# A change to a kernel

A Trainium2 kernel in raw Bass. Each change is traced through the code before it is run; then its result is given, and at the end why.

## The inputs

From the reference program:

~~~python
D_MODEL = 1024
BATCH = 1
SEQ = 256
DEPTH = 2
HEAD_DIM = 64
Q_BLOCK = 128
ROPE_THETA = 10000.0
NORM_EPS = 1e-6
A_HEADS = 8
A_KV_HEADS = 2
IDX_HEADS = 4
IDX_DIM = 64
DSA_TOPK = 256
B_HEADS = 8
B_KV_HEADS = 2
SWA_WINDOW = 128
C_HEADS = 8
C_KV_HEADS = 2
CMP_STRIDE = 16
CMP_LEN = 2 * CMP_STRIDE
CMP_HIDDEN = 128
SLC_BLOCK = 64
SLC_TOPN = 16
NSA_WINDOW = 512
D_HEADS = 8
Q_LORA = 256
KV_LORA = 128
NOPE_DIM = 64
ROPE_DIM = 32
V_DIM = 64
N_EVEN = (DEPTH + 1) // 2
N_ODD = DEPTH // 2
AB_SPLITS = (A_HEADS * HEAD_DIM, A_KV_HEADS * HEAD_DIM, A_KV_HEADS * HEAD_DIM, IDX_HEADS * IDX_DIM, IDX_DIM, IDX_HEADS, A_HEADS * HEAD_DIM, B_HEADS * HEAD_DIM, B_KV_HEADS * HEAD_DIM, B_KV_HEADS * HEAD_DIM, B_HEADS * HEAD_DIM)
AB_COLS = sum(AB_SPLITS)
AB_WIDTH = (A_HEADS + B_HEADS) * HEAD_DIM
CD_SPLITS = (C_HEADS * HEAD_DIM,) + (C_KV_HEADS * HEAD_DIM,) * 6 + (C_HEADS * 3, C_HEADS * HEAD_DIM, Q_LORA, KV_LORA, ROPE_DIM, D_HEADS * V_DIM)
DEPTH_2 = 1
N_MOD = 6
def setup_inputs(seed=0):
    out = dict(first_inputs(seed))
    for name, value in second_inputs(seed + 1).items():
        if name != "x":
            out[name + "_2"] = value
    return out
def setup_inputs(seed=0):
    import zlib
    import numpy as np
    out = dict(_drawn_inputs(seed))
    spreads = {}
    factors = {'a_qk_norm': 8.0,
     'a_kidx_norm': 3.982,
     'b_qk_norm': 8.0,
     'b_sinks': 64.0,
     'cd_norm': 4.69,
     'c_q_norm': 8.0,
     'c_k_norm': 8.0,
     'c_cmp_pe': 4.367,
     'd_q_lat_norm': 8.0,
     'd_kv_lat_norm': 7.853,
     'd_nope_norm': 8.0,
     'd_rope_norm': 8.0,
     'norm1_g_2': 40.739,
     'lambda_q1_2': 8.0,
     'lambda_k1_2': 8.0,
     'lambda_q2_2': 3.318,
     'lambda_k2_2': 8.0,
     'subln_g_2': 200.0,
     'pool_scale_2': 4.389,
     'norm2_g_2': 24.718,
     'b_router_group_2': 44.443,
     'b_router_expert_2': 48.363,
     'final_g_2': 25.505}
    for name, (base, spread) in spreads.items():
        noise = np.random.default_rng([zlib.crc32(name.encode()), seed]).standard_normal(out[name].shape)
        drawn = base * np.exp(spread * noise) if base else spread * noise
        out[name] = jnp.asarray(drawn.astype(out[name].dtype))
    for name, factor in factors.items():
        out[name] = (out[name] * factor).astype(out[name].dtype)
    return out
~~~

## The kernel

This version passes the check below. Parts that the changes do not touch are left out, as marked.

~~~python
import math
from contextlib import ExitStack
import numpy as np
import concourse.bass as bass
from concourse import mybir
P = 128
D = 1024
SEQ = 256
NT = SEQ // P
KD = D // P
HD = 64
NEG = -1.0e30
REMOVED = -3.0e38
EPS = 1e-6
TOPK_ROUNDS = min(256, SEQ // 4) // 8
N_CMP = SEQ // 16 - 1
NE = 32
FC = 4
CAP = 32
QUADS = NE // 4
# ... lines 21 to 36 left out
    at, out = 0, {}
# ... lines 38 to 43 left out
CONST_SIZES = [("ident", P), ("cos64", NT * 64), ("sin64", NT * 64), ("cos32", NT * 32), ("sin32", NT * 32),
               ("ccos", 64), ("csin", 64), ("cosE", NT * 16), ("sinE", NT * 16), ("causal", P), ("band", P),
               ("cmpmask", NT * 16), ("rank", 8), ("fold", 64), ("before", P), ("iota", CAP)]
# ... lines 47 to 51 left out
    at, out = 0, {}
# ... lines 53 to 58 left out
UNITS = ([("B", g, t) for t in range(NT) for g in range(2)] + [("A", g, t) for t in range(NT) for g in range(2)],
         [("S", g, t) for t in range(NT) for g in range(2)] + [("W", g, t) for t in range(NT) for g in range(2)],
         [("D", g, t) for t in range(NT) for g in range(2)],
# ... lines 62 to 64 left out
def build(nc, x, ab_w, ab_out_w, cd_w, cmp_w1, cmp_w2, uq_w, ukv_w, cd_out_w, ada_w, ada_b, in_w, pool_mt, pool_w,
# ... lines 66 to 69 left out
    with ctx:
        def sb(name, shape, dt=F32):
            return ctx.enter_context(nc.sbuf_tensor(name, shape, dt))
# ... lines 73 to 88 left out
        def upto(name, n):
            return sem(name), before_stage.get(name, 0) + n
        def sem(name):
            name = stage_of.get(name, name)
            if name not in made:
                made[name] = ctx.enter_context(nc.semaphore("s_" + name))
            return made[name]
        ring = [sb(f"ring{i}", [P, SLOT]) for i in range(SLOTS)]
        X = sb("X", [P, NT, D])
        hT = sb("hT", [P, KD, SEQ])
        Y = sb("Y", [P, NT, AB_N])
        MOD = sb("MOD", [P, 6, D])
# ... lines 101 to 108 left out
        st = sb("st", [P, 64])
        st2 = sb("st2", [P, 64])
# ... lines 111 to 130 left out
        WT = sb("WT", [P, NT, NE])
        banks = ctx.enter_context(nc.psum_tensor("banks", [P, 8, 512], F32))
        bank = [banks[:, i, :] for i in range(8)]
        MK = sb("MK", [P, NT, NE])
        PM = sb("PM", [P, NT, NE])
        crowd = sb("crowd", [P, 1], mybir.dt.int32)
        zerob = sb("zerob", [P, 512], BF16)
        extra = sb("extra", [P, D])
        def const(name, rows=P):
            a, n = CO[name]
            return C[0:rows, a:a + n]
        def small(name, rows=P):
            a, n = SM[name]
            return SMB[0:rows, a:a + n]
        ident = const("ident")
        scrA = PB[:, :, :].rearrange("p a n -> p (a n)")
        scrB = PTB[:, :, :, :].rearrange("p a b n -> p (a b n)")
        mod_flat = MOD[:, :, :].rearrange("p a n -> p (a n)")
        Dk = mod_flat[:, 3584:5120].rearrange("p (t n) -> p t n", t=NT)
        Dv = mod_flat[:, 5120:6144].rearrange("p (t n) -> p t n", t=NT)
        vc_own = scrB[:, 512:1024]
        yacc = [Y[:, t, D:2 * D] for t in range(NT)]
        hid, sig = [QT[:, 4 * i:4 * i + 4, :] for i in range(2)]
        def ada_part(c):
            return QT[:, 13:15, :] if c < 7 else hT[:, 6:8, :]
        qt_flat = QT[:, :, :].rearrange("p a n -> p (a n)")
        def part(a, n, k=1):
            return qt_flat[:, a:a + n].rearrange("p (k n) -> p k n", k=k)
        XG = part(0, 1024, KD)
        GX = part(1024, 1024)[:, 0, :]
        SIG = qt_flat[64:128, 2048:2304]
        HID = qt_flat[0:64, 2304:2560]
        HG = qt_flat[:, 2560:2688]
        ones = qt_flat[:, 2688:2816]
        YE = qt_flat[:, 2816:3840]
# ... lines 166 to 171 stand in the diff
        def add_cols(tag, w, total, k=KD):
            for c in range(-(-total // 512)):
                n = min(512, total - 512 * c)
                chunks.append((f"{tag}{c}", [(0, k * n, k, rows(w, k)[:, :, 512 * c:512 * c + n])],
                               (f"{tag}_mm", 2 * c + 2)))
        def add_piece(tag, w, at, widths, c):
            n = widths[c]
            chunks.append((f"{tag}{c}", [(0, KD * n, KD, rows(w, KD)[:, :, at[c]:at[c] + n])], (f"{tag}_mm", 2 * c + 2)))
        def add_ada(lo, hi):
            for c in range(lo, hi):
                chunks.append((f"ada{c}", [(0, SLOT, KD, rows(ada_w, KD)[:, :, 512 * c:512 * c + 512])],
                               ("ada_mm", c + 1)))
        for c in range(6):
            add_piece("abin", ab_w, AB_AT, AB_WIDTHS, c)
        add_ada(0, 7)
        add_cols("about", ab_out_w, D)
        for c in range(3):
            add_piece("cdin", cd_w, CD_AT, CD_WIDTHS, c)
        chunks.append(("cmpw", [(0, SLOT, 32, cmp_w1)], ("cmp_hid", 1)))
        chunks.append(("lat", [(0, 1536, 2, rows(uq_w, 2)), (1536, 1024, 1, rows(ukv_w, 1)),
                               (2560, 128, 2, cmp_w2)], ("uq_mm", 3)))
        for c in range(3, 6):
            add_piece("cdin", cd_w, CD_AT, CD_WIDTHS, c)
        chunks.append(("scratch", [], ("dq_T", 8)))
        add_ada(7, 10)
        add_cols("cdout", cd_out_w, D)
        chunks.append(("rows", [(0, D, 1, norm_rows[:, 0:1]), (D, D, 1, norm_rows[:, 2:3])], ("final_row", 1)))
        add_cols("win", in_w, 2048)
        add_ada(10, 11)
        chunks.append(("pool", [(0, 2048, 8, pool_mt), (2048, 512, 4, pool_w), (2560, D, 1, norm_rows[:, 1:2])],
                       ("G_rows", 2)))
        add_ada(11, 12)
        add_cols("wout", out_w, D)
# ... lines 205 to 233 left out
        def expert_weight(e, s, j):
# ... lines 235 to 237 left out
            if isinstance(e, int) and e == 2 and j == 1:
                return lambda k: MOD[:, 1 + k // 2, 512 * (k % 2):512 * (k % 2) + 512]
# ... lines 240 to 251 left out
        def last_quad(q):
            return isinstance(q, int) and q == QUADS - 1
        def expert_of(q, s):
            return q * 4 + s, last_quad(q) and s == 3
        def hidden_psum(q):
            return bank[3] if last_quad(q) else bank[2][:, 256:512]
        def gathered_weight(q, s, j):
# ... lines 259 to 261 left out
            if (e, j) == (2, 2):
                return lambda c: (X[:, 0, :], X[:, 1, :], SMB[:, KD:KD + D], extra[:, :])[c]
            if (e, j) == (3, 0):
                return lambda k: hT[:, 2 * k:2 * k + 2, :].rearrange("p a n -> p (a n)") if k < 4 else \
                    Y[:, (k - 4) // 2, D + 512 * (k % 2):D + 512 * (k % 2) + 512]
# ... lines 267 to 285 left out
        def _(sp):
# ... lines 287 to 330 left out
            sp.dma_start(mod_flat[:, D:5 * D].rearrange("p (k n) -> p k n", k=KD), srcs[1](2)).then_inc(sem("ahead1"), 16)
            def load_pairs(slot_free):
# ... lines 333 to 338 left out
                with sp.Fori(2, NE // 2 - 1) as i:
# ... lines 340 to 345 left out
                for j in (2, 3, 4, 5):
                    slot_free(j, NE - 4 + j // 3)
                    load_expert(j, NE - 2 + j // 3)
# ... lines 349 to 358 left out
            with sp.If(crowded == 0):
# ... lines 360 to 362 left out
                sp.dma_start(SMB[:, KD:KD + D].unsqueeze(1), down2[:, 2:3, :]).then_inc(sem("ahead2"), 16)
                sp.dma_start(extra[:, :].unsqueeze(1), down2[:, 3:4, :]).then_inc(sem("ahead2"), 16)
                sp.dma_start(hT_flat.rearrange("p (k n) -> p k n", k=4), gate3[:, 0:4, :]).then_inc(sem("ahead3"), 16)
                sp.dma_start(Y[:, :, D:2 * D].rearrange("p t (k n) -> p t k n", k=2),
# ... lines 367 to 373 left out
                for e in range(6, NE - 2):
                    for j in range(3):
                        load_gathered(3 * (e % 2) + j, e, e - 2)
                for e in (NE - 2, NE - 1):
                    for j in range(2):
                        load_gathered(3 * (e % 2) + j, e, e - 2)
                load_gathered(2, NE - 2, NE - 4)
                sp.wait_ge(*upto("g_down", NE - 2))
                down = srcs[2](NE - 1)
# ... lines 383 to 387 left out
            for t in range(NT):
                for c in range(2):
                    sp.wait_ge(*upto("out", 2 * t + c + 1))
                    sp.dma_start(out[t * P:(t + 1) * P, 512 * c:512 * c + 512], X[:, t, 512 * c:512 * c + 512])\
                      .then_inc(sem("st"), 16)
            sp.wait_ge(*upto("st", 32 * NT))
# ... lines 394 to 400 left out
        def _(pool):
            pool.memset(mhalf[:, :], -0.5).then_inc(sem("half"), 1)
            pool.wait_ge(*upto("half", 1))
            for n, (name, a, k) in enumerate(ROOTS):
                r = N_CMP if name == "kc" else P
                pool.wait_ge(*upto("ms", n + 1))
                pool.tensor_tensor(rs[0:r, a:a + k], st2[0:r, a:a + k], mhalf[0:r, a:a + k], ALU.pow)\
                    .then_inc(sem("root"), 1)
                if name == "dh1":
                    for t in range(NT):
# ... lines 411 to 413 left out
                        pool.tensor_tensor(q3, q3, small("gain_dq").unsqueeze(1).to_broadcast([P, 8, 96]), ALU.mult)\
                            .then_inc(sem("l_gain"), 1)
                        pool.tensor_tensor(k3[:, :, 0:64], k3[:, :, 0:64],
                                           small("gain_dk").unsqueeze(1).to_broadcast([P, 8, 64]), ALU.mult)\
                            .then_inc(sem("l_gain"), 1)
        @block.scalar
        def _(act):
            def sumsq(src, dst, name, scratch):
                act.activation(scratch, src, ACT.Square, accum_out=dst).then_inc(sem(name), 1)
            def turned_rows(tag, t, col=None):
                act.wait_ge(*upto(tag + "_T", 2 * t + 1))
                ts = slice(t * P, (t + 1) * P)
# ... lines 426 to 446 left out
            def squares_of_x(name, t):
                sumsq(X[:, t, :], st[:, t:t + 1], name + "_ss", Y[:, t, D:2 * D])
            exps = [0]
            def exp_unit(u):
# ... lines 451 to 455 left out
                scale = 96 ** -0.5 if kind == "D" else 0.125
# ... lines 457 to 462 left out
            def evac_PT(u):
# ... lines 464 to 467 left out
                act.activation(PTB[:, u % 2, 0:nb, :], banks[:, 4:4 + nb, :], ACT.Copy).then_inc(sem("ptA"), 1)
# ... lines 469 to 500 left out
            for t in range(NT):
                act.wait_ge(*upto("abin_mm", t + 1))
                act.activation(scrA[:, 512 + 64 * t:576 + 64 * t], bank[t][:, AB["ki"]:AB["ki"] + 64], ACT.Square,
                               accum_out=st[:, 32 * t:32 * t + 1])
# ... lines 505 to 521 left out
            act.wait_ge(*upto("ms", ROOT["abk1"]))
# ... lines 523 to 547 left out
            def sum_squares(t, i, src, squares):
                act.activation(squares, src, ACT.Square, accum_out=st[:, 8 * t + i:8 * t + i + 1])
# ... lines 550 to 570 left out
            act.activation(hcT[:, 32:160].rearrange("p (g r n) -> p g r n", g=2, r=4),
                           bank[6][:, 32:64].rearrange("p (g n) -> p g n", g=2).unsqueeze(2).to_broadcast([P, 2, 4, 16]),
# ... lines 573 to 660 left out
            def silu_gates(e, first=False):
                for c in range(FC):
                    act.wait_ge(*upto("gu_mm", e * FC + (c + 1)))
                    if c == 0 and not first:
                        act.wait_ge(*upto("hid", e * FC))
                    act.activation(sig[:, c, :], bank[c][:, 0:SEQ], ACT.Silu).then_inc(sem("hid_e"), 1)
            def take_tokens(q, half):
                act.wait_ge(*upto("g_x", 2 * q + half + 3))
                act.wait_ge(*upto("g_gu", 4 * q))
                act.activation(XG[:, 4 * half:4 * half + 4, :],
                               bank[3 * half][:, :].rearrange("p (k n) -> p k n", k=4), ACT.Copy).then_inc(sem("g_xc"), 1)
            def gathered_silu(e):
                act.wait_ge(*upto("g_gu", e + 1))
                if e > 0:
                    act.wait_ge(*upto("g_hid", e))
                act.activation(SIG, bank[1][0:64, 0:256], ACT.Silu).then_inc(sem("g_sig"), 1)
            def take_hidden(e):
                act.wait_ge(*upto("g_ht", e + 1))
                if e > 0:
                    act.wait_ge(*upto("g_down", e))
                act.activation(HG, hidden_psum(e // 4)[:, 0:128], ACT.Copy).then_inc(sem("g_hc"), 1)
            act.wait_ge(*upto("g_x", 1))
            act.activation(GX[:, 0:512], bank[0][:, :], ACT.Copy).then_inc(sem("g_rowa"), 1)
            act.wait_ge(*upto("g_x", 3))
            act.activation(XG[:, 0:4, :], bank[0][:, :].rearrange("p (k n) -> p k n", k=4), ACT.Copy)\
               .then_inc(sem("g_xc"), 1)
            act.wait_ge(*upto("flag", 1))
            crowded = act.value_load(crowd[0:1, 0:1], min_val=0, max_val=1)
            with act.If(crowded == 0):
                for e in range(NE):
                    gathered_silu(e)
                    take_hidden(e)
# ... lines 693 to 701 stand in the diff
                    silu_gates(e)
                for t in range(NT):
                    act.wait_ge(*upto("res", t + 1))
                    squares_of_x("fin", t)
        @block.vector
        def _(v):
            count = {}
            def go(ins, name):
                ins.then_inc(sem(name), 1)
                count[name] = count.get(name, 0) + 1
            def link(ins, name="dve"):
                go(ins, name)
                v.wait_ge(*upto(name, count[name]))
            roots = [0]
            def means(k, scale, rws=P, a=0, eps=EPS):
                go(v.tensor_scalar(st2[0:rws, a:a + k], st[0:rws, a:a + k], scale, eps, ALU.mult, ALU.add), "ms")
            def rooted():
                roots[0] += 1
                v.wait_ge(*upto("root", roots[0]))
            def root(k, scale, rws=P):
                means(k, scale, rws)
                rooted()
            def turned_rows(tag, t, col=None):
                v.wait_ge(*upto(tag + "_T", 2 * t + 2))
                dst = hT[:, 4:8, t * P:(t + 1) * P]
                src = bank[5 + 2 * t][:, :].rearrange("p (k n) -> p k n", k=4)
                if col is None:
                    go(v.tensor_copy(dst, src), tag + "_Tv")
                else:
                    a = SM[col][0]
                    go(v.tensor_tensor(dst, src, bc_dim(SMB[:, a + 4:a + 8], 4, P), ALU.mult), tag + "_Tv")
            def evac_cols(tag, total, cs_):
# ... lines 734 to 737 left out
            def scale_x(name, t, rows_=None):
                v.wait_ge(*upto(name + "_ss", t + 1))
                means(1, 1.0 / D, a=t)
                rooted()
                if rows_ is None:
                    go(v.tensor_scalar(Y[:, t, 0:D], X[:, t, :], rs[:, t:t + 1], None, ALU.mult), name + "_xn")
                else:
                    go(v.scalar_tensor_tensor(out=Y[:, t, 0:D], in0=Y[:, t, 0:D], scalar=rs[:, t:t + 1],
                                              in1=MOD[:, rows_[1], :], op0=ALU.mult, op1=ALU.add), name + "_xn")
            def add_x(tag, j, gate=None, scale=None):
                c, t = j // 2, j % 2
                cols = slice(512 * c, 512 * c + 512)
                v.wait_ge(*upto(tag + "_mm", j + 1))
                src = bank[j % 4][:, :]
                if gate is not None:
                    link(v.tensor_tensor(tmp[:, :], src, MOD[:, gate, cols], ALU.mult))
                    src = tmp[:, :]
                link(v.tensor_tensor(X[:, t, cols], X[:, t, cols], src, ALU.add), tag + "_x")
                if scale is not None:
                    link(v.tensor_tensor(Y[:, t, cols], X[:, t, cols], MOD[:, scale, cols], ALU.mult))
# ... lines 758 to 768 left out
            def bc_heads(ap, n, d=HD, rws=P):
                return ap.unsqueeze(1).to_broadcast([rws, n, d])
            def bc_dim(ap, n, d=HD, rws=P):
                return ap.unsqueeze(2).to_broadcast([rws, n, d])
            def rope(z, n, cos, sin, dim, a, b, last, rws=P):
# ... lines 774 to 777 left out
                if last:
                    go(v.tensor_tensor(z, a, b, ALU.add), last)
# ... lines 780 to 784 left out
            def max_unit(u):
# ... lines 786 to 788 left out
                o = slice(4 * u, 4 * u + 4)
                scale = 96 ** -0.5 if kind == "D" else 0.125
                b = 2 * (u % 2)
                link(v.tensor_reduce(mx[:, o].rearrange("p (g r) -> p g r", g=2),
                                     banks[:, b:b + 2, 0:2 * K].rearrange("p g (r k) -> p g r k", r=2), AX.X, ALU.max))
# ... lines 794 to 802 left out
            def post(u):
                kind, g, t = ALL_UNITS[u]
                o = slice(4 * u, 4 * u + 4)
# ... lines 806 to 811 left out
                if kind in "SW":
# ... lines 813 to 825 left out
                if kind == "D":
# ... lines 827 to 858 left out
            def ada_rows(u):
                c = ada_during(u)
                if c is not None:
                    ada(c)
                    if c == 10:
                        arrived(v, "pool")
                        link(v.scalar_tensor_tensor(out=MOD[:, 4, :], in0=MOD[:, 4, :], scalar=1.0,
                                                    in1=weights("pool")[:, 2560:2560 + D], op0=ALU.add, op1=ALU.mult),
                             "G_rows")
            def latent_sums(t):
                v.wait_ge(*upto("d_sq", 2 * t + 2))
                sq = Dsq[:, t, 0:768].rearrange("p (h d) -> p h d", h=8)
                s0 = st[:, 24 * t:24 * t + 24]
# ... lines 872 to 875 left out
                means(24, 1.0 / HD, a=24 * t)
# ... lines 877 to 891 left out
            def heads_normed(t):
                v.wait_ge(*upto("esub_sq", t + 1))
                o = slice(4 * t, 4 * t + 4)
                link(v.tensor_reduce(st[:, o], heads(Y[:, t, 2048:2560], 4, 128), AX.X, ALU.add))
                means(4, 1.0 / 128, a=4 * t)
# ... lines 897 to 912 left out
            go(v.tensor_copy(identb[:, :], ident), "masks")
            go(v.tensor_copy(bandcaus[:, P:2 * P], const("causal")), "masks")
            go(v.tensor_copy(bandcaus[:, 0:P], const("band")), "masks")
            go(v.tensor_reduce(own_head[:, :], ident.rearrange("p (h n) -> p h n", n=16), AX.X, ALU.add), "own_head")
            go(v.memset(kcT[:, :, :], 0.0), "own_head")
            v.wait_ge(*upto("c_e", 1))
            go(v.tensor_copy(silu_c[:, :, :], cs[:, 1, :].unsqueeze(2).to_broadcast([P, KD, 32])), "silu_c")
# ... lines 920 to 929 left out
            def index_columns(t):
                v.wait_ge(*upto("ab_sq", t + 1))
                link(v.tensor_reduce(st[:, 32 * t + 1:32 * t + 3], heads(scrA[:, P * t:P * t + P], 2), AX.X, ALU.add))
                means(3, 1.0 / HD, a=32 * t)
# ... lines 934 to 937 left out
                go(v.tensor_copy(tmp[:, P * t:P * t + P].rearrange("p (a d) -> p a d", a=2),
                                 Y[:, t, AB["ki"]:AB["ki"] + 64].unsqueeze(1).to_broadcast([P, 2, 64])), "ab_i")
                wi = Y[:, t, AB["wi"]:AB["wi"] + 4]
                link(v.tensor_scalar(wi, wi, (64 * 4) ** -0.5, None, ALU.mult))
            def sliding_keys(t):
                v.wait_ge(*upto("ab_sq", 3 + t))
                a = 32 * t + 3
                link(v.tensor_reduce(st[:, a:a + 2], heads(scrA[:, 256 + P * t:384 + P * t], 2), AX.X, ALU.add))
                means(2, 1.0 / HD, a=a)
# ... lines 947 to 951 left out
            def queries(c, t):
                v.wait_ge(*upto("ab_sq", 2 * c + t + 1))
                a, at = 32 * t + (5, 13)[c - 2], (1024, 0)[c - 2] + 512 * t
                link(v.tensor_reduce(st[:, a:a + 8], heads(scrA[:, at:at + 512], 8), AX.X, ALU.add))
                means(8, 1.0 / HD, a=a)
# ... lines 957 to 1005 left out
            for half in range(2):
                for g in range(2):
                    n = 16 - half
                    go(v.tensor_tensor(cmp_x[half][:, g, 0:n, :], cin[:, g, half:16, :],
                                       pe[:, 16 * half:16 * half + 16].unsqueeze(1).to_broadcast([P, n, 16]), ALU.add),
                       "cmp_in")
            for t in range(NT):
                v.wait_ge(*upto("cd_sq", t + 1))
                s0, m0 = st[:, 8 * t:8 * t + 8], st2[:, 8 * t:8 * t + 8]
                link(v.tensor_reduce(s0[:, 3:7], heads(scrA[:, 256 * t:256 * t + 256], 4), AX.X, ALU.add))
                for i, n in enumerate((256, 128, 32)):
                    go(v.tensor_scalar(m0[:, i:i + 1], s0[:, i:i + 1], 1.0 / n, EPS, ALU.mult, ALU.add), "dve")
                go(v.tensor_scalar(m0[:, 3:7], s0[:, 3:7], 1.0 / HD, EPS, ALU.mult, ALU.add), "ms")
# ... lines 1019 to 1048 left out
            def query_sums(t):
                v.wait_ge(*upto("qc_sq", t + 1))
                a = 16 + 8 * t
                link(v.tensor_reduce(st[:, a:a + 8], heads(scrA[:, 1024 + 512 * t:1536 + 512 * t], 8), AX.X, ALU.add))
                means(8, 1.0 / HD, a=a)
# ... lines 1054 to 1068 left out
            link(v.tensor_reduce(st[0:N_CMP, 32:34], heads(kcv[0:N_CMP, 2, :], 2), AX.X, ALU.add))
            means(2, 1.0 / HD, N_CMP, a=32)
# ... lines 1071 to 1087 left out
            for g in range(2):
                r = slice(64 * g, 64 * g + 64)
# ... lines 1090 to 1101 left out
            def compressed_shift(t):
                s0 = st[:, 24 * t:24 * t + 24]
                v.wait_ge(*upto("c_score", t + 1))
                pc = tmp[:, 128 * t:128 * t + 128].rearrange("p (h n) -> p h n", h=8)
                late = C[:, cm + 16 * t:cm + 16 * t + N_CMP].unsqueeze(1).unsqueeze(1).to_broadcast([P, 2, 4, N_CMP])
# ... lines 1107 to 1113 left out
            def compressed_sums(t):
                s0 = st[:, 24 * t:24 * t + 24]
# ... lines 1116 to 1125 left out
            def compressed_outputs():
                for t in range(NT):
                    compressed_sums(t)
                for t in range(NT):
                    v.wait_ge(*upto("c_pv", t + 1))
                    link(v.tensor_tensor(heads(Y[:, t, 0:512], 8), heads(bank[6 + t][:, :], 8),
                                         bc_dim(st[:, 24 * t + 16:24 * t + 24], 8), ALU.mult), "c_done")
# ... lines 1133 to 1153 left out
            link(v.scalar_tensor_tensor(out=MOD[:, 1, :], in0=MOD[:, 1, :], scalar=1.0, in1=weights("rows")[:, 0:D],
                                        op0=ALU.add, op1=ALU.mult), "G_rows")
            add_and_norm("cdout", "e1", "e1x", rows_=(1, 0))
            link(v.tensor_scalar(MOD[:, 0, :], weights("rows")[:, D:2 * D], math.sqrt(D), None, ALU.mult), "final_row")
# ... lines 1158 to 1181 left out
            def each(ap, n):
                return ap.unsqueeze(2).to_broadcast([P, NT, n])
            def first_best(vals, n, hot, sc):
                link(v.tensor_reduce(st[:, 0:2], vals, AX.X, ALU.max))
                link(v.tensor_tensor(sc, vals, each(st[:, 0:2], n), ALU.is_equal))
                link(v.tensor_tensor(sc, sc, rank[:, 0:n].unsqueeze(1).to_broadcast([P, NT, n]), ALU.mult))
                link(v.tensor_reduce(st[:, 2:4], sc, AX.X, ALU.max))
                link(v.tensor_tensor(hot, sc, each(st[:, 2:4], n), ALU.is_equal))
# ... lines 1190 to 1194 left out
            link(v.tensor_tensor(rt[:, :, 1, 0:4], lg[:, :, 0:4], each(st[:, 0:2], 4), ALU.subtract), "r_g")
            el, masked = rt[:, :, 2, 0:8], rt[:, :, 0, 4:36].rearrange("p t (g e) -> p t g e", g=4)
            link(v.tensor_tensor(masked, masked, ghot.unsqueeze(3).to_broadcast([P, NT, 4, 8]), ALU.mult))
# ... lines 1198 to 1201 left out
            link(v.tensor_tensor(el, el, each(st[:, 0:2], 8), ALU.subtract), "r_e")
            first_best(rt[:, :, 4, 16:24], 8, hot2, rt[:, :, 4, 24:32])
            def by_group(out, vals):
                return v.tensor_tensor(out[:, :, :].rearrange("p t (g e) -> p t g e", g=4),
                                       vals.unsqueeze(2).to_broadcast([P, NT, 4, 8]),
                                       ghot.unsqueeze(3).to_broadcast([P, NT, 4, 8]), ALU.mult)
# ... lines 1208 to 1212 left out
            link(v.tensor_reduce(st[:, 4:6], hot2, AX.X, ALU.add))
            link(v.tensor_tensor(st[:, 4:6], st[:, 4:6], rt[:, :, 4, 0], ALU.mult))
            link(v.reciprocal(st[:, 6:8], st[:, 4:6]))
            link(v.tensor_tensor(hot2, hot2, each(st[:, 6:8], 8), ALU.mult))
# ... lines 1217 to 1221 left out
            def dense_experts():
# ... lines 1223 to 1225 left out
                with v.Fori(0, NE) as e:
                    for c in range(FC):
                        v.wait_ge(*upto("hid_e", e * FC + (c + 1)))
                        v.tensor_tensor(hid[:, c, :], sig[:, c, :], bank[c][:, SEQ:2 * SEQ], ALU.mult).then_inc(sem("hid"), 1)
                    v.wait_ge(*upto("down_mm", e + 1))
                    for j in range(4):
                        t, c = j // 2, j % 2
                        a = yacc[t][:, 512 * c:512 * c + 512]
                        v.scalar_tensor_tensor(out=a, in0=bank[4 + j][:, :], scalar=WT[:, t, bass.ds(e, 1)], in1=a,
                                               op0=ALU.mult, op1=ALU.add).then_inc(sem("acc"), 1)
                v.wait_ge(*upto("acc", 4 * NE))
            def quad(a, q):
                return a[:, :, 4 * q:4 * q + 4].unsqueeze(3).to_broadcast([P, NT, 4, CAP])
            def by_expert(a):
                return a.rearrange("p t (s n) -> p t s n", s=4)
            def select(q):
                if q > 0:
                    v.wait_ge(*upto("g_x", 2 * q + 2))
                    v.wait_ge(*upto("g_sw", q))
                v.tensor_tensor(by_expert(SEL), iota.unsqueeze(1).unsqueeze(1).to_broadcast([P, NT, 4, CAP]), quad(PM, q),
                                ALU.is_equal).then_inc(sem("g_sel"), 1)
            def spread(q):
                v.wait_ge(*upto("g_sel", q + 1))
                if q > 0:
                    v.wait_ge(*upto("g_swt", q))
                v.tensor_tensor(by_expert(SW), by_expert(SEL), quad(WT, q), ALU.mult).then_inc(sem("g_sw"), 1)
            def hidden(e):
                v.wait_ge(*upto("g_sig", e + 1))
                if e > 0:
                    v.wait_ge(*upto("g_ht", e))
                v.tensor_tensor(HID, SIG, bank[1][64:128, 0:256], ALU.mult).then_inc(sem("g_hid"), 1)
# ... lines 1257 to 1262 stand in the diff
                    ins = v.tensor_tensor(YE[CAP * s:CAP * s + CAP, 256 * c:256 * c + 256], bank[2][CAP * c:CAP * c + CAP, 0:256],
                                          MOD[CAP * s:CAP * s + CAP, 5, 256 * c:256 * c + 256], ALU.mult)
                ins.then_inc(sem("g_ye"), 1)
            def turned(q):
# ... lines 1267 to 1273 stand in the diff
                                        scalar=1.0, in1=MK[:, :, :], op0=ALU.add, op1=ALU.mult))
            link(v.tensor_scalar(PM[:, :, :], PM[:, :, :], -1.0, None, ALU.add))
            select(0)
            spread(0)
            link(v.tensor_reduce(st[:, 0:1], bank[2][:, 2 * NE:3 * NE], AX.X, ALU.max))
            go(v.tensor_scalar(crowd[:, :], st[:, 0:1], CAP + 0.5, None, ALU.is_gt), "flag")
            v.wait_ge(*upto("g_x", 2))
            go(v.tensor_copy(GX[:, 512:1024], bank[1][:, :]), "g_rows")
            v.wait_ge(*upto("g_x", 4))
            go(v.tensor_copy(XG[:, 4:8, :], bank[3][:, :].rearrange("p (k n) -> p k n", k=4)), "g_xv")
            v.wait_ge(*upto("flag", 1))
            crowded = v.value_load(crowd[0:1, 0:1], min_val=0, max_val=1)
# ... lines 1286 to 1291 stand in the diff
                        hidden(NE - 1)
                    if e % 4 == 0:
                        turned(q)
                        if q + 1 < QUADS:
                            select(q + 1)
# ... lines 1297 to 1305 stand in the diff
                        v.scalar_tensor_tensor(out=X[:, t, cols], in0=bank[4 + 2 * t + c][:, :], scalar=rs[:, t:t + 1],
                                               in1=MOD[:, 0, cols], op0=ALU.mult, op1=ALU.mult).then_inc(sem("out"), 1)
            with v.Else():
                dense_experts()
                for t in range(NT):
                    for c in range(2):
                        cols = slice(512 * c, 512 * c + 512)
                        v.tensor_tensor(yacc[t][:, cols], yacc[t][:, cols], MOD[:, 5, cols], ALU.mult)\
                         .then_inc(sem("gated"), 1)
                    add_experts(t)
                roots[0] -= NT
                for t in range(NT):
                    v.wait_ge(*upto("fin_ss", t + 1))
                    means(1, 1.0, a=t, eps=D * EPS)
                    rooted()
                    v.scalar_tensor_tensor(out=X[:, t, :], in0=X[:, t, :], scalar=rs[:, t:t + 1], in1=MOD[:, 0, :],
                                           op0=ALU.mult, op1=ALU.mult).then_inc(sem("out"), 2)
        @block.tensor
        def _(pe):
            def transposes(tag, srcs, before=lambda j: None):
                for j, pieces in enumerate(srcs):
                    before(j)
                    if j >= 4:
                        pe.wait_ge(*upto(tag + ("_Tv" if j % 2 else "_Ta"), (j - 4) // 2 + 1))
                    at = 0
                    for src in pieces:
                        n = 1
                        for s in src.shape[1:]:
                            n *= s
                        ins = pe.transpose(bank[4 + j % 4][0:n, at:at + P], src, ident)
                        at += P
                    ins.then_inc(sem(tag + "_T"), 1)
            def turn_rows(tag, base, t):
                for half in range(2):
                    for k in range(4):
                        a = base + 4 * half + k
                        ins = pe.transpose(bank[4 + 2 * t + half][:, k * P:(k + 1) * P], Y[:, t, a:base + D:KD], ident)
# ... lines 1343 to 1367 left out
            def score_unit(u):
# ... lines 1369 to 1372 left out
                ts = slice(t * P, (t + 1) * P)
                for h in (0, 2, 1, 3):
                    dst = score_of(u, h)
                    if kind == "D":
                        lhs, rhs = QT[0:96, 4 * g + h, ts], QT[0:96, 8 + 4 * g + h, 0:K]
                    elif kind == "E":
                        r = slice(64 * (h // 2), 64 * (h // 2) + 64)
                        lhs, rhs = QT[r, 2 * g + h % 2, ts], QT[r, 4 + 2 * g + h % 2, 0:K]
                    else:
                        q, k = {"A": (0, 8), "B": (4, 9), "S": (0, 4), "W": (0, 5)}[kind]
                        r = slice(64 * (h // 2), 64 * (h // 2) + 64)
# ... lines 1384 to 1387 left out
                for i in range(2 if kind != "E" else 0):
# ... lines 1389 to 1395 left out
                    ins = pe.matmul(dst, identb[:, :], mask.unsqueeze(1).to_broadcast([P, 2, mask.shape[1]]),
                                    start=False, stop=True)
                ins.then_inc(sem("score"), 1)
            def value(kind, g, h, kb):
# ... lines 1400 to 1402 left out
                if kind in "SW":
                    a = CD["vs" if kind == "S" else "vw"] + 64 * (h // 2)
                    return Y[:, kb, a:a + 64]
                if kind == "D":
# ... lines 1407 to 1410 left out
            def finish_unit(u, hi, c, fill=lambda u: None):
# ... lines 1412 to 1417 left out
                for kb in range(nb):
                    for h in range(4):
                        ins = pe.transpose(bank[4 + kb][:, h * P:(h + 1) * P],
                                           PB[:, u % 2, h * K + kb * P:h * K + kb * P + P], ident)
# ... lines 1422 to 1476 left out
            def turn_into(b, srcs, name):
                for i, src in enumerate(srcs):
                    ins = pe.transpose(bank[b][:, P * i:P * i + P], src, ident)
# ... lines 1480 to 1496 left out
            for t in range(NT):
                K = P * (t + 1)
                for h in range(4):
                    r = slice(64 * (h % 2), 64 * (h % 2) + 64)
# ... lines 1501 to 1530 left out
            project("about", D, first_outputs)
# ... lines 1532 to 1545 left out
            for l in range(0, 32, 2):
                half = l // 16
                for odd in range(2):
                    for i in range(2):
                        r, o = slice(64 * i, 64 * i + 64), 64 * i + 32 * odd
# ... lines 1551 to 1580 left out
            latent_queries(bank[7][:, :], 0, slice(0, 512)).then_inc(sem("uq_mm"), 1)
            pe.wait_ge(*upto("d_a", 2))
            latent_queries(bank[2][:, 0:256], 0, slice(512, 768))
            latent_queries(bank[2][:, 256:512], 1, slice(512, 768)).then_inc(sem("uq_mm"), 1)
            pe.wait_ge(*upto("d_a", 4))
            latent_queries(bank[3][:, :], 1, slice(0, 512)).then_inc(sem("uq_mm"), 1)
            project_cd(3, 0, 0)
            pe.wait_ge(*upto("kc", 1))
            pe.transpose(bank[6][:, 256:256 + N_CMP], kcv[0:N_CMP, 0, :], ident[0:N_CMP, 0:N_CMP])\
# ... lines 1590 to 1608 left out
            def compressed():
                pe.wait_ge(*upto("vc_own", 1))
                for t in range(NT):
                    pe.wait_ge(*upto("c_exp", t + 1))
                    pe.transpose(bank[4 + t][:, 0:P], tmp[:, P * t:P * t + P], ident).then_inc(sem("c_T"), 1)
# ... lines 1614 to 1639 left out
            project("cdout", D, second_outputs)
# ... lines 1641 to 1668 left out
            project("wout", D, third_outputs)
            rows_ready = normed_rows("moe", "mx")
            for t in range(NT):
# ... lines 1672 to 1678 left out
                for c in range(2):
                    ins = pe.matmul(bank[4 + 2 * t + c][:, :], ident, X[:, t, 512 * c:512 * c + 512], start=True, stop=False)
# ... lines 1681 to 1706 left out
            pe.matmul(bank[2][:, 0:NE], before, MK[:, 0, :], start=True, stop=True).then_inc(sem("place"), 1)
            pe.matmul(bank[2][:, NE:2 * NE], before, MK[:, 1, :], start=True, stop=False)
            pe.matmul(bank[2][:, NE:2 * NE], ones, MK[:, 0, :], start=False, stop=True).then_inc(sem("place"), 1)
            pe.matmul(bank[2][:, 2 * NE:3 * NE], ones, MK[:, 0, :], start=True, stop=False)
            pe.matmul(bank[2][:, 2 * NE:3 * NE], ones, MK[:, 1, :], start=False, stop=True).then_inc(sem("place"), 1)
            def gather(q, half):
                pe.wait_ge(*upto("g_sel", q + 1))
                if half == 0:
                    pe.wait_ge(*upto("g_swc", q))
                for k in range(4):
                    for t in range(NT):
                        ins = pe.matmul(bank[3 * half][:, P * k:P * k + P], Y[:, t, 4 * half + k:D:KD], SEL[:, t, :],
                                        start=(t == 0), stop=(t == NT - 1))
                ins.then_inc(sem("g_x"), 1)
            def gate_up(q, s):
                e, last = expert_of(q, s)
# ... lines 1723 to 1729 left out
                def strip(k, j):
                    wk = (wg, wu)[j // 2](k).rearrange("p (f c) -> p f c", c=FC)
                    return pe.matmul(bank[1][CAP * j:CAP * j + CAP, 0:256], XG[:, k, CAP * s:CAP * s + CAP],
                                     wk[:, :, 2 * (j % 2):2 * (j % 2) + 2], start=(k == 0), stop=(k == KD - 1))
                gathered_landed(pe, q, s, 0)
                if last:
                    for k in range(KD):
                        for j in range(2):
                            strip(k, j)
                    gathered_landed(pe, q, s, 1)
                    for k in range(KD):
                        for j in range(2, 4):
                            ins = strip(k, j)
                else:
                    gathered_landed(pe, q, s, 1)
                    for k in range(KD):
                        for j in range(4):
                            ins = strip(k, j)
                ins.then_inc(sem("g_gu"), 1)
            def turn_hidden(q, s):
                e, last = expert_of(q, s)
                pe.wait_ge(*upto("g_hid", e + 1))
                if last_quad(q):
                    pe.wait_ge(*upto("g_hc", e))
                elif not (first_quad(q) and s == 0):
                    pe.wait_ge(*upto("g_ye", e))
                for j in range(2):
                    ins = pe.matmul(hidden_psum(q)[:, 64 * j:64 * j + 64], HID[:, j:256:2], ident[0:64, 0:64],
                                    start=True, stop=True)
                ins.then_inc(sem("g_ht"), 1)
            def down(q, s):
                e, last = expert_of(q, s)
                if not last:
                    gathered_landed(pe, q, s, 2)
                pe.wait_ge(*upto("g_hc", e + 1))
                if last_quad(q):
                    pe.wait_ge(*upto("g_ye", e))
                wd = gathered_weight(q, s, 2)
                for c in range(FC):
                    if last and c % 2 == 0:
                        pe.wait_ge(*upto(f"last_down{c // 2}", 16))
                    a = 64 * (c % 2) + CAP * (c // 2)
                    for n in range(4):
                        ins = pe.matmul(bank[2][CAP * n:CAP * n + CAP, 0:256], HG[:, a:a + CAP],
                                        wd(c)[:, 256 * n:256 * n + 256], start=(c == 0), stop=(c == FC - 1))
                ins.then_inc(sem("g_down"), 1)
            def turn_spread(q):
                pe.wait_ge(*upto("g_sw", q + 1))
# ... lines 1778 to 1794 stand in the diff
                    for t in range(NT):
                        ins = pe.matmul(bank[half][:, :], SEL[:, t, :], Y[:, t, 512 * half:512 * half + 512],
                                        start=(t == 0), stop=(t == NT - 1))
                    ins.then_inc(sem("g_x"), 1)
                pe.wait_ge(*upto("g_rowa", 1))
                pe.wait_ge(*upto("g_rows", 1))
                for half in range(2):
                    for k in range(4):
                        ins = pe.transpose(bank[3 * half][:, P * k:P * k + P], GX[:, 4 * half + k:D:KD], ident)
                    ins.then_inc(sem("g_x"), 1)
            def four_experts(q):
                for s in range(4):
                    if not (last_quad(q) and s == 3):
                        gate_up(q, s)
                    if s == 0:
                        if not first_quad(q):
                            add_outputs(q - 1)
                        turn_spread(q)
                    elif s < 3 and not last_quad(q):
                        gather(q + 1, s - 1)
# ... lines 1815 to 1820 stand in the diff
            crowded = pe.value_load(crowd[0:1, 0:1], min_val=0, max_val=1)
            with pe.If(crowded == 0):
                four_experts(0)
# ... lines 1824 to 1830 stand in the diff
                for b in range(4, 8):
                    pe.matmul(bank[b][:, :], identb[:, :], zerob[:, :], start=False, stop=True)
                expert(0, 0, 0, True)
                expert(1, 1, 0, False)
                expert(2, 0, 1, False)
                expert(3, 1, 1, False)
                with pe.Fori(2, NE // 2) as i:
                    for s in range(2):
                        expert(i * 2 + s, s, i, False)
def shape_constants():
    f = np.float32
    def tables(pos, dim, theta):
        inv = np.power(f(theta), -np.arange(0, dim, 2, dtype=f) / f(dim)).astype(f)
        ang = pos.astype(f)[:, None] * inv[None, :]
        c, s = np.cos(ang), np.sin(ang)
        return np.concatenate([c, c], 1).astype(f), np.concatenate([-s, s], 1).astype(f)
    def tiles(a):
        return a.reshape(NT, P, -1).transpose(1, 0, 2).reshape(P, -1)
    pos = np.arange(SEQ)
    c = {"ident": np.eye(P, dtype=f), "rank": np.broadcast_to(8.0 - np.arange(8), (P, 8))}
    c64, s64 = tables(pos, 64, 10000.0)
    c32, s32 = tables(pos, 32, 10000.0)
    cE, sE = tables(pos, 16, 500000.0)
    c["cos64"], c["sin64"], c["cos32"], c["sin32"] = tiles(c64), tiles(s64), tiles(c32), tiles(s32)
    c["cosE"], c["sinE"] = tiles(cE), tiles(sE)
    n = np.arange(N_CMP)
    cc, cs = tables(n * 16 + 31, 64, 10000.0)
    c["ccos"], c["csin"] = (np.concatenate([a, np.zeros((P - N_CMP, 64), f)]) for a in (cc, cs))
    q, k = np.arange(P)[:, None], np.arange(P)[None, :]
    c["before"] = np.where(q < k, 1.0, 0.0)
    q64, k64 = np.arange(P)[:, None], np.arange(64)[None, :]
    c["fold"] = np.where(k64 == q64 // 64 * 32 + q64 % 32, 1.0, 0.0)
    c["iota"] = np.broadcast_to(np.arange(CAP), (P, CAP))
# ... lines 1864 to 1880 left out
def kernel(**inputs):
# ... lines 1882 to 1920 left out
    args["out"] = nc.dram_tensor("out_0", (SEQ, D), mybir.dt.float32, kind="ExternalOutput").ap()
    build(nc, **args)
    r = run_bass_kernel_spmd(nc, [feed], core_ids=[0])
    return r.results[0]["out_0"].reshape(1, SEQ, D)
~~~

## The check

Each version is built for the chip and then run in the instruction-level simulator with its race detector on. The run must end, and the outputs must be finite and agree with the reference within bounds. A version can fail by a data race, a semaphore race, a deadlock, NaN or inf, wrong values, a read of memory that it has not written, or a refusal by the build. The simulator fills memory that was never written with NaN and refuses most reads of bytes that still belong to an earlier tile. The race detector takes semaphore waits and drains, with what follows from them, as order. Queue order serves between TensorE's matmuls and transposes, except in the row-tile case below; on another engine it does not order a compute instruction's write after an earlier compute instruction's read, whatever the distance. It also counts as data races, when nothing orders them, two engines on one PSUM bank and 32-partition quadrant, reads included; two matmuls from different row tiles of one tiling mode into one bank and quadrant; and two Pool instructions in which different Q7 cores both read or both write the same 16 partitions, the cores being counted from each operand's start partition. A wait on an engine's compute instruction covers its earlier compute instructions. Most reads of SBUF or PSUM bytes last written under another tensor's name are refused, padding included.

## Change 1, to the kernel above

~~~diff
--- before.py
+++ after.py
@@ -166,6 +166,8 @@
         def spare(a):
             return Y[:, 0, 2048 + a:2304 + a].rearrange("p (t n) -> p t n", t=NT)
         SEL, SW, SWT = spare(0), spare(256), spare(512)
+        SW_LAST = SEL
+        SWT_LAST, GATE_LAST, YE_LAST = GX[:, 0:256].rearrange("p (t n) -> p t n", t=NT), GX[:, 256:512], GX[:, 512:768]
         chunks = []
         def rows(w, k):
             return w.rearrange("(p k) n -> p k n", k=k)
@@ -693,9 +695,10 @@
                     if e % 4 == 3 and e // 4 + 1 < QUADS:
                         for half in range(2):
                             take_tokens(e // 4 + 1, half)
-                for b in range(4):
-                    act.wait_ge(*upto("sums", b + 1))
-                    sumsq(bank[4 + b][:, :], st[:, b:b + 1], "sum_ss", Y[:, b // 2, D + 512 * (b % 2):D + 512 * (b % 2) + 512])
+                for t in range(NT):
+                    act.wait_ge(*upto("sums", t + 1))
+                    sumsq(banks[:, 4 + 2 * t:6 + 2 * t, :], st[:, t:t + 1], "sum_ss",
+                          Y[:, t, D:2 * D].rearrange("p (c n) -> p c n", c=2))
             with act.Else():
                 silu_gates(0, True)
                 with act.Fori(1, NE) as e:
@@ -1257,6 +1260,10 @@
             def outputs(e):
                 s = e % 4
                 v.wait_ge(*upto("g_down", e + 1))
+                if e == NE - 1:
+                    v.wait_ge(*upto("g_gl", 4))
+                    v.tensor_tensor(YE_LAST, bank[2][:, 0:256], GATE_LAST, ALU.mult).then_inc(sem("g_ye"), 1)
+                    return
                 if s == 0 and e > 0:
                     v.wait_ge(*upto("g_add", e // 4))
                 for c in range(4):
@@ -1267,7 +1274,17 @@
                 v.wait_ge(*upto("g_swt", q + 1))
                 if q > 0:
                     v.wait_ge(*upto("g_add", q))
-                v.tensor_copy(SWT, bank[0][:, 0:256].rearrange("p (t n) -> p t n", t=NT)).then_inc(sem("g_swc"), 1)
+                ins = v.tensor_copy(SWT, bank[0][:, 0:256].rearrange("p (t n) -> p t n", t=NT))
+                if q == QUADS - 1:
+                    ins = v.tensor_copy(SWT_LAST, bank[0][:, 256:512].rearrange("p (t n) -> p t n", t=NT))
+                ins.then_inc(sem("g_swc"), 1)
+            def last_apart():
+                v.wait_ge(*upto("g_x", 2 * QUADS + 2))
+                v.wait_ge(*upto("g_sw", QUADS))
+                v.tensor_copy(by_expert(SW_LAST), by_expert(SW)[:, :, 3:4, :].to_broadcast([P, NT, 4, CAP])).then_inc(sem("g_swl"), 1)
+                for n in range(4):
+                    v.tensor_copy(GATE_LAST[CAP * n:CAP * n + CAP, :], MOD[CAP * n:CAP * n + CAP, 5, 256 * n:256 * n + 256])\
+                     .then_inc(sem("g_gl"), 1)
             v.wait_ge(*upto("mk", 1))
             v.wait_ge(*upto("place", 3))
             link(v.scalar_tensor_tensor(out=PM[:, :, :], in0=bank[2][:, 0:2 * NE].rearrange("p (t e) -> p t e", t=NT),
@@ -1286,6 +1303,8 @@
             with v.If(crowded == 0):
                 for e in range(NE):
                     q = e // 4
+                    if e == NE - 4:
+                        last_apart()
                     if e < NE - 1:
                         hidden(e)
                     if e == NE - 2:
@@ -1297,9 +1316,8 @@
                             spread(q + 1)
                     outputs(e)
                 for t in range(NT):
-                    o = slice(2 * t, 2 * t + 1)
-                    v.wait_ge(*upto("sum_ss", 2 * t + 2))
-                    go(v.tensor_scalar(st2[:, t:t + 1], st[:, o], st[:, 2 * t + 1:2 * t + 2], D * EPS, ALU.add, ALU.add), "ms")
+                    v.wait_ge(*upto("sum_ss", t + 1))
+                    means(1, 1.0, a=t, eps=D * EPS)
                     rooted()
                     for c in range(2):
                         cols = slice(512 * c, 512 * c + 512)
@@ -1778,17 +1796,26 @@
                 pe.wait_ge(*upto("g_xc", q * 2 + 1))
                 for t in range(NT):
                     ins = pe.transpose(bank[0][:, P * t:P * t + P], SW[:, t, :], ident)
+                if last_quad(q):
+                    pe.wait_ge(*upto("g_swl", 1))
+                    for t in range(NT):
+                        ins = pe.transpose(bank[0][:, 256 + P * t:256 + P * t + P], SW_LAST[:, t, :], ident)
                 ins.then_inc(sem("g_swt"), 1)
-            def add_outputs(q, last=False):
+            def add_outputs(q, n=4):
                 pe.wait_ge(*upto("g_swc", q + 1))
-                pe.wait_ge(*upto("g_ye", q * 4 + 4))
+                pe.wait_ge(*upto("g_ye", q * 4 + n))
                 for j in range(4):
-                    ins = pe.matmul(bank[4 + j][:, :], SWT[:, j // 2, :], YE[:, 512 * (j % 2):512 * (j % 2) + 512],
-                                    start=False, stop=last)
-                    if last:
-                        ins.then_inc(sem("sums"), 1)
-                if not last:
-                    ins.then_inc(sem("g_add"), 1)
+                    ins = pe.matmul(bank[4 + j][:, :], SWT[0:CAP * n, j // 2, :],
+                                    YE[0:CAP * n, 512 * (j % 2):512 * (j % 2) + 512], start=False, stop=False)
+                ins.then_inc(sem("g_add"), 1)
+            def add_last():
+                pe.wait_ge(*upto("g_ye", NE))
+                for t in range(NT):
+                    for n in range(4):
+                        strip = slice(CAP * n, CAP * n + CAP)
+                        ins = pe.matmul(bank[4 + 2 * t + n // 2][:, 256 * (n % 2):256 * (n % 2) + 256], SWT_LAST[strip, t, :],
+                                        YE_LAST[strip, :], start=False, stop=True)
+                    ins.then_inc(sem("sums"), 1)
             def gather_rows():
                 pe.wait_ge(*upto("g_sel", 1))
                 for half in range(2):
@@ -1815,6 +1842,8 @@
                     turn_hidden(q, s)
                     if last_quad(q) and s == 2:
                         gate_up(q, 3)
+                    if last_quad(q) and s == 3:
+                        add_outputs(q, 3)
                     down(q, s)
             gather_rows()
             pe.wait_ge(*upto("flag", 1))
@@ -1824,7 +1853,7 @@
                 with pe.Fori(1, QUADS - 1) as q:
                     four_experts(q)
                 four_experts(QUADS - 1)
-                add_outputs(QUADS - 1, last=True)
+                add_last()
             with pe.Else():
                 pe.wait_ge(*upto("g_xc", 1))
                 pe.wait_ge(*upto("g_xv", 1))
~~~

### Trace

1. The hunks in order.
   - Names: `SW_LAST = SEL` (Y columns). `SWT_LAST`, `GATE_LAST`, `YE_LAST` are GX columns 0:256, 256:512, 512:768.
   - Scalar tail: four one-bank `sumsq` calls become two over two banks each (4-5, 6-7), waiting `sums` 1 and 2.
   - `outputs`: expert 31 gets one 128-partition product from bank 2 into `YE_LAST`, after `g_gl` 4.
   - `turned`: the last quad also copies bank 0 columns 256:512 to `SWT_LAST`. New `last_apart` fills `SW_LAST` and `GATE_LAST` (`g_swl`, `g_gl`), called at e = 28.
   - Vector tail: `means(1, 1.0, a=t, eps=D*EPS)` after `sum_ss` t+1.
   - Tensor: `turn_spread` adds two transposes, `add_outputs` takes n experts, and `add_last` adds eight matmuls into banks 4 to 7. Calls: `add_outputs(q, 3)` at s = 3 of the last quad, `add_last()` at the end.

2. Is GX free when it is reused? Its writers are `g_rowa` and `g_rows`; its readers are the transposes in `gather_rows`, which raise `g_x` to 3 and 4. `last_apart` waits `g_x` 2*8+2 = 18. The count is 4 from `gather_rows` plus 2 for each of quads 1 to 7, which is 18. So all transposes are done before Vector writes `GATE_LAST`, and `SWT_LAST` and `YE_LAST` follow later on the same engine. Each is the same tensor, so no foreign name is involved. Whether a prefetch in the omitted weight lines lands there is not printed.

3. Is SEL free for `SW_LAST`? SEL's last readers are `gather(7, 0)` and `gather(7, 1)`, which give `g_x` 17 and 18, and `spread(7)`, which gives `g_sw` 8. Both counts are awaited before the copy. The copy's source `by_expert(SW)[:, :, 3:4, :]` is ordered by `g_sw` 8 too. It repeats expert 31's 32 token columns four times, so after the transpose every 32-row strip of `SWT_LAST` holds that expert's weights. This one closes.

4. Does the early `last_apart` deadlock? At e = 28 Vector has finished `outputs(27)`, so `g_down` 28 was met. TensorE issues `gather(7, 0)` and `gather(7, 1)` at s = 1 and 2 of quad 6, before `down(6, 3)`. `turn_spread(7)` waits `g_swl` 1, which comes before `hidden(28)` and depends on nothing later from TensorE. There is no cycle.

5. `turn_spread(7)` writes bank 0 columns 0:512. The preceding Scalar reader is `take_tokens(7, 0)`. `g_xc` is 1 after the first copy and reaches 2q at (q, 0), 2q+1 at (q, 1); the wait for 15 covers both. Vector's two copies then follow `g_swt` 8, and `g_swc` rides on the second. Since a wait on a compute instruction covers earlier compute instructions of the engine, both are ready for TensorE.

6. The last quad's counts. At s = 3, `turn_hidden` needs `g_hid` 32, which `hidden(31)` supplies at e = 30 ahead of `outputs(30)`. Then `add_outputs(7, 3)` waits `g_swc` 8 and `g_ye` 28+3 = 31, supplied by `outputs(30)` after `g_down` 31. `down(7, 3)` then raises `g_down` 32. `outputs(31)` waits for that and `g_gl` 4, then raises `g_ye` to 32. `add_last` waits `g_ye` 32. The counts agree.

7. Values of the new product. `down` writes bank 2 strip n with output columns 256n to 256n+255 for 32 tokens. `GATE_LAST` strip n holds MOD row 5 columns 256n onward, so `YE_LAST` strip n is the gated slice. In `add_last`, strip n goes to bank 4+2t+n//2 at columns 256*(n%2), which is the same output slice. `add_outputs(7, 3)` uses rows 0:96, experts 28 to 30 only. Expert 31 is added once.

8. Scalar and Vector tails. `sums` reaches t+1 on the last matmul of t, later in TensorE order than the others, so banks 4+2t and 5+2t are finished for that read. The sum over 1024 values goes to `st[:, t]`, and `means` multiplies by 1 and adds D*EPS, matching the former arithmetic. TensorE meanwhile writes banks 6 and 7 while Scalar reads 4 and 5, which are different banks. Vector's output reads of banks 4+2t and 5+2t follow `sum_ss` t+1 through `ms` and `root`.

9. Row tiles in `add_last`. The lines are:
   `for n in range(4): strip = slice(CAP * n, CAP * n + CAP)`
   `pe.matmul(bank[4 + 2 * t + n // 2][:, 256 * (n % 2):...], SWT_LAST[strip, t, :], YE_LAST[strip, :], ...)`
   For t = 0:
   - n = 0 contracts partitions 0:32 into bank 4 columns 0:256, all 128 partitions.
   - n = 1 contracts partitions 32:64 into bank 4 columns 256:512, all 128 partitions.
   - n = 2 contracts 64:96 into bank 5 columns 0:256.
   - n = 3 contracts 96:128 into bank 5 columns 256:512.

   For t = 1 the same pairs fall in banks 6 and 7. The row position follows the operands' start partitions, so n = 0 and n = 1 are different 32-row tiles of one mode.

10. Can queue order or disjoint columns separate them? The Trainium skill's PSUM page says two TensorE writes from different row tiles of one tiling mode into one bank and quadrant raise the collision error, and that different row tiles may not access one bank at the same time. The rule is by bank and quadrant, so columns 0:256 against 256:512 do not help. Its TensorE page shows matmuls in distinct row groups running concurrently, about 4 ns apart. The only wait in `add_last` is `g_ye` NE before both loops; none stands between n = 0 and n = 1. The increment on `sums` comes after n = 3 and nothing on TensorE waits for it. All four quadrants of bank 4 are therefore written by two unordered row tiles.

11. Is this also met in `add_outputs(q, 3)`? It has 96 rows starting at partition 0 in every matmul, so there is one row position and no such pair. `strip` in `gate_up` contracts all 128 rows and differs only in column position. `down` likewise. The collision is confined to `add_last`.

12. Weighing: dataflow, counts and arithmetic hold, so deadlock and wrong values are not expected to come first. The four pairs in banks 4, 5, 6 and 7 are unordered on every run of the uncrowded branch. The forecast is a data race reported at the n = 1 matmul of `add_last` against n = 0 in bank 4.

Verdict before the run: it fails with a data race (chance of passing: 4 in 100).

### Result

The version failed with a data race.

~~~text
PsumBankConflict: PSUM bank conflict (core 0): PE WRITE(banks) and the earlier PE WRITE(banks) both use PSUM bank 4, partitions 0-31, and nothing orders them: the earlier instruction is PE instruction #3025 and engine PE is only synchronized with PE instructions through #3024. PSUM collision: two Tensor Engine matmuls from different row tiles (stationary operands at SBUF partitions 0 and 32, tiling mode 32x128) write the same PSUM bank quadrant (partitions 0-127 and 0-127) without ordering. The PE array runs different row tiles of one tiling mode concurrently; on trn2 this is NRT error 1004 (PSUM_COLLISION) at 4 or more fp32 columns per matmul and silently wrong sums at 1-2 columns.
Prior Instruction I-5309 :  PE Matmult wait:S[s_g_ye]>=32 out=[dt.float32@banks_set+2048:[[4096, 128], [1, 256]]] in=[dt.float32@QT_set+1536:[[4096, 32], [1, 256]], dt.float32@QT_set+1024:[[4096, 32], [1, 128]]] start_tensor_calc=False stop_tensor_calc=True tile_size=(32, 128) tile_position=(0, 0) 
Current Instruction I-5310 :  PE Matmult out=[dt.float32@banks_set+2304:[[4096, 128], [1, 256]]] in=[dt.float32@QT_set+132608:[[4096, 32], [1, 256]], dt.float32@QT_set+132096:[[4096, 32], [1, 128]]] start_tensor_calc=False stop_tensor_calc=True tile_size=(32, 128) tile_position=(32, 0) 
~~~

## Trying a fix

Steps 9 and 10 found this: instructions I-5309 and I-5310 are n = 0 and n = 1 of `add_last` at t = 0, positions (0, 0) and (32, 0) in mode 32x128, both in bank 4. A completed semaphore wait must separate the even and odd strips of every bank.

~~~diff
--- before.py
+++ after.py
@@ -697,5 +697,5 @@
                             take_tokens(e // 4 + 1, half)
                 for t in range(NT):
-                    act.wait_ge(*upto("sums", t + 1))
+                    act.wait_ge(*upto("sums", t + 2))
                     sumsq(banks[:, 4 + 2 * t:6 + 2 * t, :], st[:, t:t + 1], "sum_ss",
                           Y[:, t, D:2 * D].rearrange("p (c n) -> p c n", c=2))
@@ -1811,10 +1811,14 @@
             def add_last():
                 pe.wait_ge(*upto("g_ye", NE))
-                for t in range(NT):
-                    for n in range(4):
-                        strip = slice(CAP * n, CAP * n + CAP)
-                        ins = pe.matmul(bank[4 + 2 * t + n // 2][:, 256 * (n % 2):256 * (n % 2) + 256], SWT_LAST[strip, t, :],
-                                        YE_LAST[strip, :], start=False, stop=True)
-                    ins.then_inc(sem("sums"), 1)
+                for odd in range(2):
+                    if odd:
+                        pe.wait_ge(*upto("sums", 1))
+                    for t in range(NT):
+                        for n in (odd, 2 + odd):
+                            strip = slice(CAP * n, CAP * n + CAP)
+                            ins = pe.matmul(bank[4 + 2 * t + n // 2][:, 256 * odd:256 * odd + 256], SWT_LAST[strip, t, :],
+                                            YE_LAST[strip, :], start=False, stop=True)
+                        if odd or t == NT - 1:
+                            ins.then_inc(sem("sums"), 1)
             def gather_rows():
                 pe.wait_ge(*upto("g_sel", 1))
~~~

The four even-strip matmuls use banks 4 to 7 once each and complete before the odd ones start, so no bank holds two unordered row tiles. `sums` reaches 1 after the even pass, then 2 and 3, matching Scalar's waits. Each later increment follows the counted ones on TensorE. Remaining risks are a left-out stage table that fixes the total of `sums`, or a tail fault hidden so far; both look smaller than the chance of a pass. Chance of passing: 86 in 100.

The patched version stopped with an error in the simulator.

~~~text
RuntimeError: I-5314: start=False matmul into banks outside an open accumulation group in that PSUM bank (none started, already stopped, or the data belongs to another group): missing start=True?
~~~

### A second try, on top of the first

The PSUM conflict of the first message is gone; the first patch fell short on a second fault that the collision had hidden. I-5314 is a `start=False` matmul into `banks` whose bank has no open accumulation group. Counting from I-5309, the four even-strip matmuls take I-5309 to I-5312 and the wait I-5313, so I-5314 is likely strip 1 at t = 0, into bank 4. Change 1 sets `stop=True` on every matmul of `add_last`, while two of them enter each bank. Strip 0 writes columns 0:256 and closes bank 4's group, which `add_outputs` had left open with `stop=False`; strip 1, at columns 256:512, then finds it closed. Banks 5, 6 and 7 repeat this. A repair must leave the group open in the even pass and close it at each bank's last matmul, the odd one.

~~~diff
--- before.py
+++ after.py
@@ -1818,5 +1818,5 @@
                             strip = slice(CAP * n, CAP * n + CAP)
                             ins = pe.matmul(bank[4 + 2 * t + n // 2][:, 256 * odd:256 * odd + 256], SWT_LAST[strip, t, :],
-                                            YE_LAST[strip, :], start=False, stop=True)
+                                            YE_LAST[strip, :], start=False, stop=(odd == 1))
                         if odd or t == NT - 1:
                             ins.then_inc(sem("sums"), 1)
~~~

Each of banks 4 to 7 now gets one even matmul with the group left open and one odd matmul that closes it, after the wait on `sums`. Scalar reads a pair of banks only after their odd matmuls. The new risk is that the closing matmul covers columns 256:512 alone; the last message speaks of a group in the bank, and one half already closed the other, so this should serve. Later tail faults remain possible. Chance of passing: 86 in 100.

The patched version passed the check.

The passing run confirms both edits together under the simulator; the patched version was not run on a chip. The patch cures the collision: the wait on `sums` puts the even strips' completion before any odd strip. It gives up the overlap of even and odd strips, and keeps the rest of the change. The second try's worry about columns 0:256 proved unfounded. The printed code shows no other place to mend.

## Why change 1 failed

The Trainium skill's PSUM page decides the case: different row tiles of one tiling mode may not write one bank and quadrant at the same time, whatever their columns. Before the change, `add_outputs` used all 128 rows of `SWT` and `YE`, so its matmuls had one row position.

The second run showed another rule, the simulator's, for the matmuls of this kernel: a `start=False` matmul needs an open accumulation group in its bank, and `stop=True` closes that group over all the bank's columns on the partitions written, not only for the columns written. Other partitions of the bank stay open: in `gate_up`, `strip(k, 0)` stops at k = 7 and `strip(k, 1)` then adds to the next 32 partitions of bank 1 with `start=False`. Before the change each bank got one closing matmul, its last.

The collision would harm a chip too: each matmul writes 256 fp32 columns, and the PSUM page measured error 1004 at four or more. The stop flag would not: the same page reports no observable effect of `last_mm` on hardware.

The trace in hindsight. The forecast was right. Step 10 decided it, with the strips and banks laid out in step 9; step 12 even named the printed pair. The trace did not look at the `stop` flags, and the collision hid that fault until the first repair ran.

Step 2 left open a prefetch into GX in omitted lines. The patched version passed with the same GX reuse, which settles that point for the simulator. Step 4 relies on `spread(7)` having been issued before `last_apart`. The code bears this out: `spread(q + 1)` stands under `if e % 4 == 0` and `if q + 1 < QUADS`, so `spread(7)` is issued at e = 24. The first message names only bank 4; the pairs in banks 5, 6 and 7 follow from the same code. The patched version has no such unordered pair in any of the four.

To carry over. When a full-height matmul is split into 32-row contractions, list the row start and PSUM bank of each: different row tiles of one tiling mode writing the same bank and quadrant need a completion wait or an explicit drain between them, even on disjoint columns. Where several `start=False` matmuls add to one open group in a bank and quadrant, set `stop=True` only on the last of them, even if their columns are disjoint; a later group there may open again with `start=True`.
